# A change to a kernel

A Trainium2 kernel in raw Bass. Each change is traced through the code before it is run; then its result is given, and at the end why.

## The inputs

From the reference program:

~~~python
D_MODEL = 1024
BATCH = 1
SEQ = 256
DEPTH = 2
DEC_BATCH = 8
DEC_SEQ = 1
PAST_LEN = 2048
PAGE_SIZE = 128
N_HEADS = 8
HEAD_K = D_MODEL // N_HEADS
HEAD_V = D_MODEL // N_HEADS
CHUNK = 32
CONV_W = 3
D_FF = 7 * D_MODEL // 2
N_EXPERTS = 8
TOP_K = 2
N_EVEN = (DEPTH + 1) // 2
N_ODD = DEPTH // 2
EPS = 1e-6
kernel_name = "hgrn2_shortconv_moe_hybrid_step"
F32 = jnp.float32
_drawn_inputs = setup_inputs
def setup_inputs(seed: int = 0) -> dict:
    key = jax.random.key(seed)
    ks = jax.random.split(key, 20)
    n = lambda k, s, sc: jax.random.normal(k, s, F32) * sc
    D = D_MODEL
    return {
        "x_prompt": n(ks[0], (BATCH, SEQ, D), 1.0),
        "x_sample": n(ks[1], (DEC_BATCH, DEC_SEQ, D), 1.0),
        "state_hgrn": n(ks[2], (DEC_BATCH, N_EVEN, N_HEADS, HEAD_K, HEAD_V), 0.5),
        "state_conv": n(ks[3], (DEC_BATCH, N_ODD, CONV_W - 1, D), 1.0),
        "norm_mix": 1.0 + n(ks[4], (DEPTH, D), 0.02),
        "norm_ffn": 1.0 + n(ks[5], (DEPTH, D), 0.02),
        "norm_final": 1.0 + n(ks[6], (D,), 0.02),
        "hgrn_w_in": n(ks[7], (N_EVEN, D, 4 * D), D ** -0.5),
        "hgrn_lb": n(ks[8], (DEPTH + 1, D), 0.1),
        "hgrn_g_norm": 1.0 + n(ks[9], (N_EVEN, D), 0.02),
        "hgrn_w_out": n(ks[10], (N_EVEN, D, D), D ** -0.5),
        "conv_w_in": n(ks[11], (N_ODD, D, 3 * D), D ** -0.5),
        "conv_w": n(ks[12], (N_ODD, CONV_W, D), CONV_W ** -0.5),
        "conv_w_out": n(ks[13], (N_ODD, D, D), D ** -0.5),
        "ffn_w1": n(ks[14], (N_EVEN, D, D_FF), D ** -0.5),
        "ffn_w3": n(ks[15], (N_EVEN, D, D_FF), D ** -0.5),
        "ffn_w2": n(ks[16], (N_EVEN, D_FF, D), D_FF ** -0.5),
        "moe_router": n(ks[17], (N_ODD, D, N_EXPERTS), D ** -0.5),
        "moe_w1": n(ks[18], (N_ODD, N_EXPERTS, D, D_FF), D ** -0.5),
        "moe_w3": n(jax.random.fold_in(ks[19], 0), (N_ODD, N_EXPERTS, D, D_FF), D ** -0.5),
        "moe_w2": n(jax.random.fold_in(ks[19], 1), (N_ODD, N_EXPERTS, D_FF, D), D_FF ** -0.5),
    }
def setup_inputs(seed=0):
    import zlib
    import numpy as np
    out = dict(_drawn_inputs(seed))
    spreads = {}
    factors = {}
    for name, (base, spread) in spreads.items():
        noise = np.random.default_rng([zlib.crc32(name.encode()), seed]).standard_normal(out[name].shape)
        drawn = base * np.exp(spread * noise) if base else spread * noise
        out[name] = __import__('jax').numpy.asarray(drawn.astype(out[name].dtype))
    for name, factor in factors.items():
        out[name] = (out[name] * factor).astype(out[name].dtype)
    return out
~~~

## The kernel

This version passes the check below. Parts that the changes do not touch are left out, as marked.

~~~python
from contextlib import ExitStack
import concourse.bass as bass
from concourse import mybir
ALU = mybir.AluOpType
ACT = mybir.ActivationFunctionType
AX = mybir.AxisListType
F32 = mybir.dt.float32
F32R = mybir.dt.float32r
BF16 = mybir.dt.bfloat16
I32 = mybir.dt.int32
P = 128
EPS = 1e-6
# ... lines 13 to 17 left out
def build(nc, x_prompt, x_sample, state_hgrn, state_conv, norm_mix, norm_ffn, norm_final,
# ... lines 19 to 21 left out
    D = x_prompt.shape[2]
# ... lines 23 to 25 left out
    DT = D // P
# ... lines 27 to 33 left out
    FB = FF // FW
    E = moe_router.shape[2]
# ... lines 36 to 44 left out
    SLOTS = 3 * P
# ... lines 46 to 50 left out
    with ExitStack() as ctx:
# ... lines 52 to 76 left out
        before = keep("before", [P, P])
# ... lines 78 to 101 left out
        (xrows, vrows, brows), _ = region(
            R0, ("xrows", [P, TT, D], F32), ("vrows", [NV, P], F32), ("brows", [2 * B, D], F32))
# ... lines 104 to 128 left out
        (zeros,), o = region(R0 + 6 * size([P, 4, T], F32), ("zeros", [P, 2 * D], F32))
        assert o <= Z1
        UE = 2 + TP + 3 * B
        (zc, ue, yc, cg, cgr), o = region(
            R0, ("zc", [P, 2 * DT, T], F32), ("ue", [P, DT, UE], F32),
            ("yc", [P, DT, UE - 2], F32), ("cg", [P, DT, 2 + B], F32), ("cgr", [2 + B, D], F32))
        assert o <= N0
        conv_end = o
        (xr,), o = region(xh_at, ("xr", [P, TT, D], F32))
        assert o <= xh_at + 2 * size([P, DT, T], F32)
        (ybuf, gfin), o = region(xn_at, ("ybuf", [P, D], F32), ("gfin", [P, D], F32))
        assert o <= xh_at
        (xs, xgh, xgl, xg, hs, hx, hth, htl), o = region(
            R0, ("xs", [P, TT, D], F32), ("xgh", [P, DT, P], F32R), ("xgl", [P, DT, P], F32R),
            ("xg", [P, D], F32), ("hs", [P, FW], F32), ("hx", [P, FW], F32),
# ... lines 144 to 154 left out
        (gffn,), _ = region(W2_AT + 2 * size([P, PW], F32R), ("gffn", [P, D], F32))
        (back1, back2, yrows), _ = region(raw_at, ("back1", [P, TT, D], F32),
                                          ("back2", [P, TT, D], F32), ("yrows", [P, TT, D], F32))
        xg_rows = nc.dram_tensor("xg_rows", (E * SLOTS, D), F32).ap()
        y_rows = nc.dram_tensor("y_rows", (E * SLOTS, D), F32).ap()
        FILL = E * SLOTS // (FB - 1)
        assert FILL * (FB - 1) == E * SLOTS and FILL % (2 * P) == 0
# ... lines 162 to 167 left out
        def sem(name):
            if name not in sems:
                sems[name] = ctx.enter_context(nc.semaphore(name))
            return sems[name]
# ... lines 172 to 202 left out
        raw_loaded = [sem(f"raw_loaded{i}") for i in range(RAW)]
        hi_done, lo_done, used = sem("hi_done"), sem("lo_done"), sem("pieces_used")
        block = ctx.enter_context(nc.Block())
        def out_state(sp, h):
            sp.wait_ge(sem("state_new"), h + 1)
            sp.wait_ge(sem("state_read"), h + 1)
            sp.dma_start(hgrn_sample[:, 0, h].rearrange("b k v -> k b v"), st_of(h)
                         ).then_inc(sem(f"state_out{h % 4}"), 16)
        def jobs(eng, head, body):
            head(0, 0, 0)
            with eng.Fori(0, E - 1) as e:
                body(e, e, e * SLOTS, True)
            body(E - 1, E - 1, (E - 1) * SLOTS, False)
            more = eng.value_load(flag[0:1, NS:NS + 1], min_val=0, max_val=1)
            with eng.If(more > 0):
                count = eng.alloc_register("jobs_done")
                eng.reg_mov(count, E)
                with eng.Fori(1, 3) as c:
                    with eng.Fori(0, E) as e:
                        col = c * E + e
                        here = eng.value_load(flag[0:1, bass.ds(col, 1)], min_val=0, max_val=1)
                        with eng.If(here > 0):
                            k = eng.snap(count, min_val=E, max_val=3 * E)
                            head(k, e, e * SLOTS + c * P)
                            body(k, e, e * SLOTS + c * P, False)
                            eng.reg_add(count, count, 1)
                            eng.nop()
                        eng.end_ifs()
                        eng.nop()
            eng.end_ifs()
        @block.sync
        def _(sp):
            def chunk(n, src, slot=None):
                if slot is None:
                    slot = n % RAW
                if not isinstance(n, int) or n >= RAW:
                    sp.wait_ge(lo_done, n * 2 - (2 * RAW - 2))
                k, w = src.shape[1], src.shape[2]
                dst = raw[:, slot, :].rearrange("p (k w) -> p k w", k=k)
                sp.dma_start(dst, src).then_inc(raw_loaded[slot], 16)
            sp.dma_start(xrows[:, 0:BLK, :], x_prompt[0].rearrange("(b p) d -> p b d", p=P)
                         ).then_inc(sem("x_loaded"), 16)
            sp.dma_start(xrows[0:B, BLK, :], x_sample[:, 0, :]).then_inc(sem("x_loaded"), 16)
            for src, row in ((norm_mix, 0), (norm_ffn, 16), (norm_final, 32), (hgrn_lb, 40),
                             (hgrn_g_norm, 64), (conv_w[0], 72)):
                if len(src.shape) == 1:
                    v, n = src.rearrange("(a q) -> a q", q=P), 8
                else:
                    v, n = src.rearrange("r (a q) -> (r a) q", q=P), 8 * src.shape[0]
                sp.dma_start(vrows[row:row + n, :], v).then_inc(sem("small_loaded"), 16)
            sp.dma_start(brows[:, :], state_conv.rearrange("b o r d -> (b o r) d")
                         ).then_inc(sem("small_loaded"), 16)
            sp.dma_start(router[:, :, :], kp(moe_router[0])).then_inc(sem("small_loaded"), 16)
            for c in range(8):
                n = IN_ORDER[c]
                chunk(C_IN + c, kp(hgrn_w_in[0])[:, :, FW * n:FW * (n + 1)])
            for c in range(2):
                chunk(C_OUT + c, kp(hgrn_w_out[0])[:, :, FW * c:FW * (c + 1)])
            chunk(C_FFN, kp(ffn_w1[0])[:, :, 0:FW])
            def in_state(h):
                if h >= 4:
                    sp.wait_ge(sem(f"state_out{h % 4}"), 16)
                if h == 0:
                    sp.wait_ge(sem("q2_ready"), 2)
                if h == 2:
                    sp.wait_ge(sem("turned1"), 1)
                    sp.wait_ge(sem("padded"), 2)
                if h == 3:
                    sp.wait_ge(sem("o_mm"), 1)
                if h == 7:
                    sp.wait_ge(sem("d_mm"), 2 * BLK)
                sp.dma_start(st_of(h), state_hgrn[:, 0, h].rearrange("b k v -> k b v")
                             ).then_inc(sem(f"state_in{h % 4}"), 16)
            for h in range(4):
                in_state(h)
            out_state(sp, 0)
            for h in range(1, 4):
                out_state(sp, h)
                in_state(h + 3)
            in_state(7)
# ... lines 283 to 300 stand in the diff
                chunk(C_CIN + c, kp(conv_w_in[0])[:, :, FW * n:FW * (n + 1)])
            for c in range(2):
                chunk(C_COUT + c, kp(conv_w_out[0])[:, :, FW * c:FW * (c + 1)])
            def expert(w, e, k0, kn):
                tiles = w.shape[2] // P
                return w[0].rearrange("e (k p) n -> p (e k) n", p=P)[:, bass.ds(e * tiles + k0, kn), :]
            def rows_in(k, row):
                sp.wait_ge(sem("xg_turned"), k)
                sp.dma_start(xg[:, :], xg_rows[bass.ds(row, P), :]).then_inc(sem("xg_loaded"), 16)
            def head(k, e, row):
                n = k * JOB + C_MOE
                if not isinstance(k, int):
                    rows_in(k, row)
                chunk(n, expert(moe_w1, e, 0, DT)[:, :, 0:FW], 0)
                chunk(n + 1, expert(moe_w3, e, 0, DT)[:, :, 0:FW], 1)
            def body(k, e, row, ahead):
                n = k * JOB + C_MOE
                with sp.Fori(0, FB - 1) as i:
                    m = n + i * 3 + 2
                    cols = bass.ds(i * FW + FW, FW)
                    chunk(m, expert(moe_w1, e, 0, DT)[:, :, cols], 2)
                    chunk(m + 1, expert(moe_w3, e, 0, DT)[:, :, cols], 0)
                    chunk(m + 2, expert(moe_w2, e, i * 4, 4), 1)
                if ahead:
                    rows_in(k + 1, row + SLOTS)
                    chunk(n + (JOB - 1), expert(moe_w1, e + 1, 0, DT)[:, :, 0:FW], 2)
                    chunk(n + JOB, expert(moe_w3, e + 1, 0, DT)[:, :, 0:FW], 0)
                    chunk(n + (JOB + 1), expert(moe_w2, e, 4 * (FB - 1), 4), 1)
                else:
                    chunk(n + (JOB - 1), expert(moe_w2, e, 4 * (FB - 1), 4), 2)
                if not isinstance(k, int):
                    return
                sp.wait_ge(sem("flags"), 1)
            jobs(sp, head, body)
            for t in range(BLK):
                sp.wait_ge(sem(f"y_rows{t}"), 1)
                sp.dma_start(y_prompt[0, P * t:P * (t + 1), :], yrows[:, t, :]).then_inc(sem("stored"), 16)
            sp.wait_ge(sem(f"y_rows{BLK}"), 1)
            sp.dma_start(y_sample[:, 0, :], yrows[0:B, BLK, :]).then_inc(sem("stored"), 16)
            sp.wait_ge(sem("stored"), 16 * TT)
            for i in range(4):
                sp.wait_ge(sem(f"state_out{i}"), 32)
            sp.wait_ge(sem("prompt_state_out"), 32)
            sp.wait_ge(sem("conv_out"), 48)
        @block.gpsimd
        def _(pool):
            g = nc.gpsimd
            made = sem("pool_made")
            g.memset(ident[:, :], 0.0).then_inc(made, 1)
            g.memset(ones[:, :], 1.0).then_inc(made, 1)
            g.memset(causal[:, :], 1.0).then_inc(made, 1)
            g.memset(before[:, :], 1.0).then_inc(made, 1)
            g.memset(eps[:, :], EPS).then_inc(made, 1)
            g.iota(iota[:, :], [[1, P]], base=0, channel_multiplier=0,
                   allow_small_or_imprecise_dtypes=True).then_inc(made, 1)
            pool.wait_ge(made, 6)
            g.affine_select(out=ident[:, :], in_=ident[:, :], compare_op=ALU.not_equal, fill=1.0,
                            base=0, pattern=[[-1, P]], channel_multiplier=1).then_inc(made, 1)
            c3 = causal[:, :].rearrange("p (c t) -> p c t", t=CH)
            g.affine_select(out=causal[:, :], in_=causal[:, :], compare_op=ALU.is_ge, fill=0.0,
                            base=0, pattern=[[1, P]], channel_multiplier=-1).then_inc(made, 1)
            g.affine_select(out=before[:, :], in_=before[:, :], compare_op=ALU.is_gt, fill=0.0,
                            base=0, pattern=[[1, P]], channel_multiplier=-1).then_inc(made, 1)
            pool.wait_ge(made, 9)
            g.affine_select(out=c3, in_=c3, compare_op=ALU.is_ge, fill=0.0,
                            base=0, pattern=[[-CH, CPB], [0, CH]], channel_multiplier=1
                            ).then_inc(sem("consts"), 1)
            g.memset(pb[:, :, :], 0.0).then_inc(sem("pb_cleared"), 1)
            pool.wait_ge(sem("banded"), 1)
            pool.wait_ge(sem("kv_low"), 2)
            pool.wait_ge(sem("turned1"), 1)
            for u in range(2 * DT):
                h, j = u // 2, u % 2
                if u >= 2:
                    pool.wait_ge(sem("outer_mm"), u - 1)
                g.tensor_tensor(vbd[:, j, :, :],
                                vs[:, h, :].bitcast(F32).unsqueeze(1).to_broadcast([BR, 4, P]),
                                band[:, 4 * j:4 * j + 4].unsqueeze(2).to_broadcast([BR, 4, P]),
                                ALU.mult).then_inc(sem("vbd_ready"), 1)
# ... lines 380 to 385 stand in the diff
                pool.wait_ge(sem("xs_ready"), t + 1)
                for choice in range(2):
                    g.indirect_dma_start(
                        out=xg_rows[:, :],
                        out_offset=bass.IndirectOffsetOnAxis(ap=idx[0:rows[t], choice, t:t + 1], axis=0),
                        in_=xs[0:rows[t], t, :], in_offset=None).then_inc(sem("dispatched"), 16)
            pool.wait_ge(sem("dispatched"), 2 * TT * 16)
            g.dma_start(xg[:, :], xg_rows[0:P, :]).then_inc(sem("first_rows_loaded"), 16)
            pool.wait_ge(sem("all_stored"), 1)
            for t in range(TT):
                for choice, dst in ((0, back1), (1, back2)):
                    g.indirect_dma_start(
                        out=dst[0:rows[t], t, :], out_offset=None, in_=y_rows[:, :],
                        in_offset=bass.IndirectOffsetOnAxis(ap=idx[0:rows[t], choice, t:t + 1], axis=0)
                        ).then_inc(sem(f"returned{t}"), 16)
        @block.scalar
        def _(act):
            a = nc.scalar
            emitted = [0]
            def hi(p, slot, half, buf):
                n3 = (p // 2) // RAW + 1 if isinstance(p, int) else None
                if n3 is not None:
                    act.wait_ge(raw_loaded[slot], 16 * n3)
                    if p >= SPLIT:
                        act.wait_ge(used, p - SPLIT + 1)
                a.activation(whi[:, buf, :], raw[:, slot, PW * half:PW * (half + 1)],
                             ACT.Copy).then_inc(hi_done, 1)
            def split_to(p):
                while emitted[0] < p:
                    q = emitted[0]
                    hi(q, (q // 2) % RAW, q % 2, q % SPLIT)
                    emitted[0] += 1
            def step(p):
                split_to(p + 1 + AHEAD)
                act.wait_ge(used, p + 1)
            def squares(which, j):
                act.wait_ge(sem("x_ready_" + which), j + 1)
                a.activation(squares_of(which)[0][:, 4 * j:4 * j + 4, :], xT[:, 4 * j:4 * j + 4, :], ACT.Square
                             ).then_inc(sem("sq_" + which), 1)
            def high_half(which, j):
                act.wait_ge(sem("xn_" + which), 4 * j + 4)
                a.activation(xh[:, 4 * j:4 * j + 4, :], xn[:, 4 * j:4 * j + 4, :], ACT.Copy
                             ).then_inc(sem("xh_" + which), 1)
            def root(which):
                act.wait_ge(sem("ss_done_" + which), 1)
                a.activation(rs[:, :], ss_bank(which)[:, 0:T], ACT.Sqrt, bias=eps[:, :],
                             scale=1.0 / D).then_inc(sem("rs_" + which), 1)
            act.wait_ge(sem("x_turned"), 1)
            a.activation(xT[:, 0:4, :], quad("x0")[:, :, 0:T], ACT.Copy).then_inc(sem("x_ready_half"), 1)
            act.wait_ge(sem("x_ready_half"), 1)
            act.sem_inc(let_go("x0"), 2)
            act.wait_ge(sem("vec_turned"), 1)
            a.activation(vecs[:, :], quad("vec")[:, 0, 0:NV], ACT.Copy).then_inc(sem("vecs_copied"), 1)
            a.activation(bufT[:, :, :, :].rearrange("p d b r -> p (d b r)"),
                         quad("vec")[:, 1, 0:2 * B * DT], ACT.Copy).then_inc(sem("vecs_copied"), 1)
            act.wait_ge(sem("vecs_copied"), 2)
            act.sem_inc(let_go("vec"), 2)
            split_to(1)
            high_half("mix0", 0)
            high_half("mix0", 1)
            squares("mix0", 0)
            squares("mix0", 1)
            split_to(1 + AHEAD)
            root("mix0")
            act.wait_ge(sem("lb_shifted"), 1)
            a.activation(lbs[:, 0:3, :], lbs[:, 0:3, :], ACT.Exp).then_inc(sem("lb_exp"), 1)
            def values(g):
                act.wait_ge(sem(f"turned{g}"), 1)
                if g:
                    act.wait_ge(sem("o_mm"), g)
                a.activation(vtok[:, :, :, :].rearrange("p b h v -> p b (h v)"),
                             quad(f"t{g}")[:, 0:2, :], ACT.Copy).then_inc(sem("vtok_ready"), 1)
                act.wait_ge(sem("vtok_ready"), g + 1)
                act.sem_inc(let_go(f"t{g}"), 1)
            def heads_out(g):
                act.wait_ge(sem("o_mm"), g + 1)
                for b in range(BLK):
                    a.activation(oT[:, 4 * g:4 * g + 4, P * b:P * (b + 1)],
                                 quad(f"o{g}")[:, b, :].rearrange("p (h t) -> p h t", h=4), ACT.Copy
                                 ).then_inc(sem("o_copied"), 1)
# ... lines 466 to 579 left out
            act.dma_start(gffn[:, :], norm_ffn[1:2, :].to_broadcast([P, D])).then_inc(sem("gffn_loaded"), 16)
# ... lines 581 to 631 left out
            a.activation(tk[:, 10, :], tk[:, 9, :], ACT.Sqrt, bias=eps[:, :], scale=1.0 / D
# ... lines 633 to 640 left out
            act.dma_start(gfin[:, :], norm_final[None, :].to_broadcast([P, D])).then_inc(sem("gfin_loaded"), 16)
# ... lines 642 to 658 left out
            def body(k, e, row, ahead):
# ... lines 660 to 694 left out
                act.dma_start(y_rows[bass.ds(row, P), :], ybuf[:, :]).then_inc(sem("y_stored"), 16)
# ... lines 696 to 699 left out
            for t in range(TT):
# ... lines 701 to 705 left out
                a.activation(tk[0:r, 12, t:t + 1], tk[0:r, 12, t:t + 1], ACT.Sqrt, bias=eps[0:r, :],
                             scale=1.0 / D).then_inc(sem("rt_final"), 1)
        @block.vector
        def _(dve):
# ... lines 710 to 749 left out
            rstd4 = rstd[:, :].unsqueeze(1).to_broadcast([P, 4, T])
# ... lines 751 to 809 left out
            def keys_queries(j):
# ... lines 811 to 815 left out
                then(v.tensor_tensor(
                    chunks(half(zf, j), 1, NC), chunks(half(zq, j), 1, NC),
                    half(plast, j)[:, :, 0:NC - 1].unsqueeze(3).to_broadcast([P, 4, NC - 1, CH]),
                    ALU.mult))
                dve.sem_inc(sem("q2_ready"), 1)
            def keys_scores(g):
# ... lines 822 to 829 left out
                then(v.tensor_tensor(
                    amask[:, :, :, :].rearrange("p b h t -> p (b h) t"),
                    quad(f"a{g}")[:, 0:2, :].rearrange("p b (h t) -> p (b h) t", h=4),
                    causal[:, :].unsqueeze(1).to_broadcast([P, BLK * 4, P]), ALU.mult))
# ... lines 834 to 896 left out
            then(v.tensor_tensor(router[:, :, :], router[:, :, :],
                                 vecs[:, VN["ffn1"]:VN["ffn1"] + DT].unsqueeze(2).to_broadcast([P, DT, E]),
# ... lines 899 to 943 left out
            for t_, src in ((kpad, kk), (vpad, z[:, 2 * DT:3 * DT, :])):
                v.tensor_copy(t_[:, :, :].rearrange("p h (i c) -> p h i c", c=32)[:, :, :, 0:B],
                              src[:, :, TP:T].unsqueeze(2).to_broadcast([P, DT, 3, B])
                              ).then_inc(sem("padded"), 1)
            keys_scores(1)
            for n, (t_, r0, bank) in enumerate(((ks, 64, 0), (vs, 32, 2))):
# ... lines 950 to 977 left out
                step(p + 1)
                then(v.tensor_tensor(xT[:, 4 * c:4 * c + 4, :], xT[:, 4 * c:4 * c + 4, :],
                                     quad(name)[:, :, 0:T], ALU.add))
                dve.sem_inc(let_go(name), 2)
            for c in range(2):
                add_quad(f"out{c}", c, 2 * (C_OUT + c))
                half_ready("ffn0", c)
                if c == 0:
                    step(2 * C_OUT + 2)
                low_half("ffn0", c)
                add_squares("ffn0", c)
            root_inverse("ffn0")
            P0 = 2 * C_FFN
            split_to(P0 + 4)
            def lo_rel(base, reg):
                n = base // 2
                dve.wait_ge(hi_done, reg * 6 + (base + 1))
                lo_ins(n % RAW, base % 2, whi[:, base % SPLIT, :], wlo[:, base % SPLIT, :])
            def ffn_scale(b, last):
                dve.wait_ge(used, last)
                if not isinstance(b, int) or b >= 1:
                    dve.wait_ge(sem("fx_ready"), b)
                v.tensor_tensor(fs[:, :, :], QA[:, :, 0:T], rstd4, ALU.mult
                                ).then_inc(sem("h1_scaled"), 1)
            def ffn_mul(b, last):
                dve.wait_ge(used, last)
                if not isinstance(b, int) or b >= 1:
                    dve.wait_ge(sem("fl_ready"), b)
                v.tensor_tensor(fx[:, :, :], QB[:, :, 0:T], rstd4, ALU.mult
                                ).then_inc(sem("h3_scaled"), 1)
                dve.wait_ge(sem("fs_ready"), b + 1)
                dve.wait_ge(sem("h3_scaled"), b + 1)
                v.tensor_tensor(fx[:, :, :], fx[:, :, :], fs[:, :, :], ALU.mult
                                ).then_inc(sem("fx_ready"), 1)
            def ffn_low(b, fh=fh, fl=fl):
                dve.wait_ge(sem("fh_ready"), b + 1)
                v.tensor_tensor(fl[:, :, :], fx[:, :, :], fh[:, :, :].bitcast(F32), ALU.subtract
                                ).then_inc(sem("fl_ready"), 1)
            def ffn_add(b, j, last):
                if j == 0:
                    dve.wait_ge(sem("w2_half"), b + 1)
                else:
                    dve.wait_ge(used, last)
                v.tensor_tensor(xT[:, 4 * j:4 * j + 4, :], xT[:, 4 * j:4 * j + 4, :],
                                (QA, QB)[j][:, :, 0:T], ALU.add).then_inc(sem("x_added"), 1)
            dve.sem_inc(sem("x_added"), 2)
            ffn_scale(0, P0 + 2)
            dve.wait_ge(sem("h1_scaled"), 1)
            dve.sem_inc(let_go("up0"), 2)
            split_to(P0 + 6)
            ffn_mul(0, P0 + 4)
            dve.sem_inc(let_go("up1"), 2)
            ffn_low(0)
            b0 = P0 + 4
            def ffn_block(i, last):
                lo_rel(b0 + 2, i)
                lo_rel(b0 + 3, i)
                ffn_scale(i + 1, i * 6 + (b0 + 2))
                lo_rel(b0 + 4, i)
                lo_rel(b0 + 5, i)
                ffn_mul(i + 1, i * 6 + (b0 + 4))
                if last:
                    ffn_low(i + 1, fh_last, fl_last)
                lo_rel(b0 + 6, i)
                ffn_add(i, 0, None)
                lo_rel(b0 + 7, i)
                ffn_add(i, 1, i * 6 + (b0 + 6))
                if not last:
                    ffn_low(i + 1)
            with dve.Fori(0, FB - 2) as i:
                ffn_block(i, False)
            ffn_block(FB - 2, True)
            emitted[0] = P0 + 4 + 6 * (FB - 1) + 2
            for j in range(2):
                ffn_add(FB - 1, j, P0 + 4 + 6 * (FB - 1) + 2)
                dve.wait_ge(sem("x_added"), 2 * FB + 1 + j)
                half_ready("mix1", j)
                low_half("mix1", j)
                add_squares("mix1", j)
                split_to(2 * C_CIN + 1 + j)
            root_inverse("mix1")
            S0 = 2 + TP
            ues = ue[:, :, S0:UE].rearrange("p d (b r) -> p d b r", r=3)
            v.memset(ue[:, :, 0:2], 0.0).then_inc(sem("ue_ready"), 1)
            v.tensor_copy(ues[:, :, :, 0:2], bufT[:, :, :, :]).then_inc(sem("ue_ready"), 1)
            zb, zcc = zc[:, 0:DT, :], zc[:, DT:2 * DT, :]
            n = UE - 2
            dve.wait_ge(sem("zero_filled"), 32 * (FB - 1))
            for c in range(6):
                p = 2 * (C_CIN + c)
                step(p)
                step(p + 1)
                kind, j = c // 2, c % 2
                ds = slice(4 * j, 4 * j + 4)
                name = f"cin{c}"
                if kind == 0:
                    then(v.tensor_tensor(zcc[:, ds, :], quad(name)[:, :, 0:T], rstd4, ALU.mult))
                    dve.sem_inc(let_go(name), 2)
                    then(v.tensor_tensor(zcc[:, ds, :], zcc[:, ds, :], rstd4, ALU.mult))
                elif kind == 1:
                    dve.wait_ge(sem("ue_ready"), 2)
                    v.tensor_tensor(ue[:, ds, 2:S0], zcc[:, ds, 0:TP], quad(name)[:, :, 0:TP],
                                    ALU.mult).then_inc(sem("ue_ready"), 1)
                    v.tensor_tensor(ues[:, ds, :, 2], zcc[:, ds, TP:T], quad(name)[:, :, TP:T],
                                    ALU.mult).then_inc(sem("ue_ready"), 1)
                    dve.wait_ge(sem("ue_ready"), 2 * j + 4)
                    dve.sem_inc(let_go(name), 2)
                    for d in range(4 * j, 4 * j + 4):
                        v.tensor_scalar(yc[:, d, :], ue[:, d, 0:n], vec("cw0", d), None, ALU.mult
                                        ).then_inc(sem("yc0"), 1)
                    for tap in (1, 2):
                        for d in range(4 * j, 4 * j + 4):
                            dve.wait_ge(sem(f"yc{tap - 1}"), d + 1)
                            v.scalar_tensor_tensor(out=yc[:, d, :], in0=ue[:, d, tap:tap + n],
                                                   scalar=vec(f"cw{tap}", d), in1=yc[:, d, :],
                                                   op0=ALU.mult, op1=ALU.add
                                                   ).then_inc(sem(f"yc{tap}"), 1)
                    dve.wait_ge(sem("yc2"), 4 * j + 4)
                    v.tensor_tensor(zb[:, ds, 0:TP], yc[:, ds, 0:TP], rstd4[:, :, 0:TP], ALU.mult
                                    ).then_inc(sem("ycr"), 1)
                    v.tensor_tensor(zb[:, ds, TP:T], yc[:, ds, S0:UE - 2:3], rstd4[:, :, TP:T],
                                    ALU.mult).then_inc(sem("ycr"), 1)
                    if j == 1:
                        v.tensor_copy(cg[:, :, 0:2], ue[:, :, TP:S0]).then_inc(sem("cg_ready"), 1)
                        v.tensor_copy(cg[:, :, 2:2 + B], ues[:, :, :, 2]).then_inc(sem("cg_ready"), 1)
                else:
                    dve.wait_ge(sem("ycr"), 2 * j + 2)
                    v.tensor_tensor(xn[:, ds, :], zb[:, ds, :], quad(name)[:, :, 0:T], ALU.mult
                                    ).then_inc(sem("by"), 2)
                    dve.wait_ge(sem("by"), 2 * j + 2)
                    dve.sem_inc(let_go(name), 2)
                    if j == 0:
                        step(p + 2)
                    low_half("cout", j)
            for c in range(2):
                if c == 0:
                    step(2 * C_COUT)
                    step(2 * C_COUT + 1)
                else:
                    split_to(2 * C_MOE)
                    dve.wait_ge(used, 2 * C_COUT + 4)
                then(v.tensor_tensor(xT[:, 4 * c:4 * c + 4, :], xT[:, 4 * c:4 * c + 4, :],
                                     quad(f"cout{c}")[:, :, 0:T], ALU.add))
                dve.sem_inc(let_go(f"cout{c}"), 2)
                dve.sem_inc(sem("x_ready_ffn1"), 1)
                if c == 0:
                    dve.wait_ge(hi_done, 2 * C_MOE + 1)
                    lo_ins(0, 0, *bufs(0))
                    dve.wait_ge(sem("conv_out"), 48)
                    dve.wait_ge(sem("prompt_state_out"), 32)
                    v.memset(tk[:, 9:11, :], 0.5).then_inc(sem("rt_cleared"), 1)
                    then(v.memset(lg[:, :, :], 0.0))
                    then(v.tensor_scalar(iote[:, :], iota[:, 0:E], -1.0, float(E), ALU.mult, ALU.add))
                    then(v.tensor_scalar(base[:, :], iota[:, 0:E], float(SLOTS), None, ALU.mult))
                    then(v.tensor_copy(before_bf[:, :], before[:, :]))
                    then(v.tensor_copy(ones_bf[:, :], ones[:, :]))
            dve.wait_ge(sem("lg_mm"), 1)
            then(v.tensor_copy(lg[:, 0:BLK, :], quad("route")[:, 0, 0:BLK * E].rearrange(
                "p (t e) -> p t e", e=E)))
            then(v.tensor_copy(lg[0:B, BLK, :], quad("route")[0:B, 0, BLK * E:TT * E]))
            def bc(t):
                return t.unsqueeze(2).to_broadcast([P, TT, E])
            iob = iote[:, :].unsqueeze(1).to_broadcast([P, TT, E])
            for n, oh in ((0, oh1), (1, oh2)):
                then(v.tensor_reduce(tk[:, n, :], lg[:, :, :], AX.X, ALU.max))
                then(v.tensor_tensor(wt[:, :, :], lg[:, :, :], bc(tk[:, n, :]), ALU.is_equal))
                then(v.tensor_tensor(wt[:, :, :], wt[:, :, :], iob, ALU.mult))
                then(v.tensor_reduce(tk[:, 2, :], wt[:, :, :], AX.X, ALU.max))
                then(v.tensor_tensor(oh[:, :, :], wt[:, :, :], bc(tk[:, 2, :]), ALU.is_equal))
                if n == 0:
                    then(v.scalar_tensor_tensor(out=lg[:, :, :], in0=oh[:, :, :], scalar=-3e38,
# ... lines 1149 to 1166 left out
            then(v.tensor_tensor(sel[:, :, :], rk, base[:, :].unsqueeze(1).to_broadcast([P, TT, E]),
# ... lines 1168 to 1267 left out
            for t in range(TT):
# ... lines 1269 to 1271 left out
                v.scalar_tensor_tensor(out=yrows[0:r, t, :], in0=back1[0:r, t, :],
                                       scalar=tk[0:r, 13, t:t + 1], in1=gfin[0:r, :],
                                       op0=ALU.mult, op1=ALU.mult).then_inc(sem(f"y_rows{t}"), 1)
        @block.tensor
        def _(pe):
# ... lines 1277 to 1454 left out
            def down(base, b, reg, fh=fh, fl=fl):
                pe.wait_ge(lo_done, base + 2 if reg is None else reg * 6 + (base + 2))
                pe.wait_ge(sem("fl_ready"), b + 1)
                for j in range(2):
                    for d in range(4):
                        for k in range(4):
                            c = (k % 2) * D + (4 * j + d) * P
# ... lines 1462 to 1571 left out
            def body(k, e, row, ahead):
# ... lines 1573 to 1578 left out
                def down_m(nth, q, reg, begin, last):
                    pe.wait_ge(sem("htl_ready"), nth + 1)
                    for half in range(2):
                        piece(k, q + half, reg)
                        high, low = bufs(q + half)
                        for c in range(2):
                            f = 2 * half + c
                            for j in range(2):
                                w = slice(D * c + 512 * j, D * c + 512 * (j + 1))
# ... lines 1588 to 1631 left out
def kernel(**inputs):
# ... lines 1633 to 1642 left out
    for i, shape in enumerate(_OUTS):
# ... lines 1644 to 1647 left out
~~~

## The check

Each version is built for the chip and then run in the instruction-level simulator with its race detector on. The run must end, and the outputs must be finite and agree with the reference within bounds. A version can fail by a data race, a semaphore race, a deadlock, NaN or inf, wrong values, a read of memory that it has not written, or a refusal by the build. The simulator fills memory that was never written with NaN and refuses most reads of bytes that still belong to an earlier tile. The race detector takes semaphore waits and drains, with what follows from them, as order. Queue order serves between TensorE's matmuls and transposes, except in the row-tile case below; on another engine it does not order a compute instruction's write after an earlier compute instruction's read, whatever the distance. It also counts as data races, when nothing orders them, two engines on one PSUM bank and 32-partition quadrant, reads included; two matmuls from different row tiles of one tiling mode into one bank and quadrant; and two Pool instructions in which different Q7 cores both read or both write the same 16 partitions, the cores being counted from each operand's start partition. A wait on an engine's compute instruction covers its earlier compute instructions. Most reads of SBUF or PSUM bytes last written under another tensor's name are refused, padding included.

## Change 1, to the kernel above

~~~diff
--- before.py
+++ after.py
@@ -283,18 +283,11 @@
             for h in range(4, DT):
                 out_state(sp, h)
             chunk(C_FFN + 1, kp(ffn_w3[0])[:, :, 0:FW])
-            def zero_rows(dst, i):
-                sp.dma_start(dst[bass.ds(i * FILL, FILL), :].rearrange("(p r s) n -> p r (s n)", p=P, s=2),
-                             zeros[:, :].unsqueeze(1).to_broadcast([P, FILL // P // 2, 2 * D])
-                             ).then_inc(sem("zero_filled"), 16)
-            sp.wait_ge(sem("zeros_made"), 1)
             with sp.Fori(0, FB - 1) as i:
                 n = i * 3 + (C_FFN + 2)
                 chunk(n, kp(ffn_w1[0])[:, :, bass.ds(i * FW + FW, FW)], (C_FFN + 2) % RAW)
-                zero_rows(xg_rows, i)
                 chunk(n + 1, kp(ffn_w3[0])[:, :, bass.ds(i * FW + FW, FW)], (C_FFN + 3) % RAW)
                 chunk(n + 2, kp(ffn_w2[0])[:, bass.ds(i * 4, 4), :], (C_FFN + 4) % RAW)
-                zero_rows(y_rows, i)
             chunk(C_FFN + 3 * FB - 1, kp(ffn_w2[0])[:, 4 * (FB - 1):4 * FB, :])
             for c in range(6):
                 n = CIN_ORDER[c]
@@ -380,6 +373,13 @@
             pool.wait_ge(sem("xh_out"), 2)
             pool.wait_ge(sem("xl_out"), 2)
             g.memset(zeros[:, :], 0.0).then_inc(sem("zeros_made"), 1)
+            pool.wait_ge(sem("zeros_made"), 1)
+            for i in range(FB - 1):
+                for n, dst in enumerate((xg_rows, y_rows)):
+                    g.dma_start(dst[FILL * i:FILL * (i + 1), :].rearrange("(p r s) n -> p r (s n)", p=P, s=2),
+                                zeros[:, :].unsqueeze(1).to_broadcast([P, FILL // P // 2, 2 * D])
+                                ).then_inc(sem("zero_filled"), 16)
+                    pool.wait_ge(sem("zero_filled"), 16 * (2 * i + n + 1))
             pool.wait_ge(sem("zero_filled"), 32 * (FB - 1))
             pool.wait_ge(sem("idx_ready"), 1)
             for t in range(TT):
~~~

### Trace

1. The diff, hunk by hunk.
- Hunk 1, sync queue: removes `zero_rows`, `sp.wait_ge(sem("zeros_made"), 1)` and the two zero fills per trip, of `xg_rows` and `y_rows`. The weight chunks stay.
- Hunk 2, Pool queue, after the `zeros` memset: adds a wait on `zeros_made`, then `FB - 1` trips of two DMAs from `zeros`. Each adds 16 to `zero_filled` and is followed by a wait.

2. Shapes. `hgrn_w_in` has 4096 columns in 8 chunks of `FW`, so FW = 512 and FB = 3584/512 = 7. `E*SLOTS` = 8*384 = 3072, and FILL = 3072/6 = 512. The slice `dst[512*i:512*(i+1), :]` viewed as `p r (s n)` with s=2 is [128, 2, 2048]. The source is [128, 2, 2048] by broadcast, since FILL//P//2 = 2. Trip 0 covers rows 0 to 511, trip 3 rows 1536 to 2047, trip 5 rows 2560 to 3071. Both DRAM tensors are fully covered. The DMA does not transpose, so the Pool queue may issue it, and a source may repeat.

3. Semaphore values. Could a wait be met by other increments? Trip 0 waits for 16 and then 32; trip 3 for 112 and 128; trip 5 for 176 and 192. Each DMA is issued only after the previous one reached its full count, so no partial count mixes. The following `pool.wait_ge(sem("zero_filled"), 32 * (FB - 1))` and DVE's wait are both for 192, the final total. This suspicion closes.

4. Deadlock. Pool reaches the fills after `xh_out` 2 and `xl_out` 2, waits that already preceded the memset. Each new wait needs only Pool's own memset or DMA. Sync loses a wait and gains none. Its chunks use `lo_done`, which does not depend on the fills. DVE's wait for 192 needs only Pool's progress. No cycle shows.

5. The write of `zeros` before its read: the memset increments `zeros_made`, and `pool.wait_ge(sem("zeros_made"), 1)` comes before the first DMA. Closed. In DRAM, the scatter into `xg_rows` follows the wait for 192 on the same queue. Sync's later `rows_in` goes through `xg_turned`, which belongs to the job pipeline fed by `first_rows_loaded`, itself issued after `dispatched`. The ACT stores to `y_rows` belong to those jobs too; their own waits are among the lines left out.

6. Reuse of the bytes of `zeros`. What writes there next, and under which wait? `zeros` starts at R0 + 6*size([P,4,T]). T = TP + B = 256 + 8 = 264, so one such block is 4*264*4 = 4224 bytes and the start is R0 + 25344. Its length is 2048*4 = 8192, so it ends at R0 + 33536.
The conv region starts at R0. `zc` is 16*264*4 = 16896 bytes. `ue` has UE = 2 + 256 + 24 = 282 and is 8*282*4 = 9024 bytes, from R0 + 16896 to R0 + 25920. `yc` starts at R0 + 25920. All these sizes are multiples of 32, so padding to 32 moves nothing. `ue` therefore shares R0 + 25344 to R0 + 25920 with `zeros`, and `yc` overlaps it as well.

7. DVE's writes there, in order. `v.memset(ue[:, :, 0:2], 0.0)` for d = 7 starts at 16896 + 7*1128 = 24792, below 25344: clear. `v.tensor_copy(ues[:, :, :, 0:2], bufT[:, :, :, :])` writes columns from S0 = 258. For d = 7 this starts at 24792 + 1032 = 25824 and runs within 25920, inside `zeros`. For d = 6 it starts at 23664 + 1032 = 24696: clear. So the last d of the copy overwrites elements 120 to 142 or so of `zeros`.
That copy stands before `dve.wait_ge(sem("zero_filled"), 32 * (FB - 1))`. The wait protects the `yc` writes and the later `ue` writes in the `cin` loop, but not this copy.

8. Did anything order the copy after the fills earlier? The sync queue issued all twelve fills before `chunk(C_FFN + 3 * FB - 1, ...)` and before the `C_CIN` chunks. DVE passes `split_to(2 * C_CIN + 1 + j)` before the copy; with `lo_rel`, this ties it through `hi_done` to ACT's `raw_loaded` waits on those later sync DMAs. If a wait on a later DMA of one queue covers the earlier ones, as the check says of an engine's instructions, the copy was covered. The Trainium skill's DMA page warns that completion is not FIFO per issuing engine, so on silicon this was thin cover, but it is the only visible link. After the change the fills are on Pool's queue, and the sync chunks carry nothing about them.

9. Does another printed chain reach from Pool's fills to that copy? After the fills Pool waits for `idx_ready` and then dispatches, which is later than the conv stage. Pool's earlier signals (`vbd_ready`, `zeros_made`) precede the fills. The printed DVE FFN loop waits on `used`, `hi_done`, `fh_ready`, `fs_ready`, `w2_half` and its own counters, none of them incremented by a fill. Some ACT and PE lines are left out and cannot be consulted. On the printed lines, the Pool DMA's read of `zeros` and DVE's copy into `ue` are unordered.

10. Timing. Each fill is 2 MiB, twelve are 24 MiB, and they run one at a time beside 42 MiB of FFN weights. They would probably end before the FFN does, so values would probably stay zero. Order, however, rests on waits, not on likely duration. The first memset of `ue` and the `zc` writes (below R0 + 16896) remain clear.

11. Weighing. Shapes, counts, DRAM coverage and progress hold. The one open place is the `ues` copy over bytes of `zeros`, issued before the wait for 192, with the sync-queue link gone. The forecast is a data race between the Pool fill DMA's read and DVE's write. It stays uncertain because an unprinted wait could order it.

Verdict before the run: it fails with a data race (chance of passing: 30 in 100).

### Result

The version failed with a data race.

~~~text
RaceCondition: Single-core race (core 0)
WRITE(ue_102) without proper synchronization with prior op READ(zeros_100) that updates zero_filled to 192, but this WRITE only waited on zero_filled >= 0. The prior op is SDMA packets on SWDGE queue 0 (qPoolDynamic) engines 0,1,2,3,4,5,6,7,8,9,10,11,12,13,14,15 (#11 on engine 0).
Prior Instruction I-695 :  PL DMACopy wait:S[zero_filled]>=176 out=[dt.float32@y_rows_set+2621440:[[2048, 256], [1, 1], [1, 2048]]] in=[dt.float32@zeros_100_set:[[2048, 128], [0, 2], [1, 2048]]] queue=qPoolDynamic mode=Copy oob_is_err=True cce_op=AluOpType.bypass single_packet=False ant_dge_precooked=False  update:S[zero_filled]+=16
Current Instruction I-2369 : DVE TensorCopy out=[dt.float32@ue_102_set+258:[[2256, 128], [282, 8], [3, 8], [1, 2]]] in=[dt.float32@bufT_64_set:[[128, 128], [1, 128]]]  update:S[ue_ready]++1
~~~

## Trying a fix

Steps 7 and 8 found it: WRITE(ue_102), the DVE TensorCopy I-2369 from `bufT`, precedes the `zero_filled` wait, while I-695, Pool's last fill, reads zeros_100 and raises the count to 192. DVE's existing wait for 192 must stand before the `ue` writes.

~~~diff
--- before.py
+++ after.py
@@ -1059,9 +1059,9 @@
             S0 = 2 + TP
             ues = ue[:, :, S0:UE].rearrange("p d (b r) -> p d b r", r=3)
+            dve.wait_ge(sem("zero_filled"), 32 * (FB - 1))
             v.memset(ue[:, :, 0:2], 0.0).then_inc(sem("ue_ready"), 1)
             v.tensor_copy(ues[:, :, :, 0:2], bufT[:, :, :, :]).then_inc(sem("ue_ready"), 1)
             zb, zcc = zc[:, 0:DT, :], zc[:, DT:2 * DT, :]
             n = UE - 2
-            dve.wait_ge(sem("zero_filled"), 32 * (FB - 1))
             for c in range(6):
                 p = 2 * (C_CIN + c)
~~~

The wait for 192 now precedes both first `ue` writes and still covers the `yc` writes. All twelve fills have then landed, since each was issued after the previous count. Pool needs nothing from DVE's conv stage to finish them, so no deadlock shows. The remaining risk is an unprinted access to the bytes of `zeros`, or to the DRAM rows, that leaned on the old sync order. The DRAM users appear to follow `first_rows_loaded`, so passing is likely. Chance of passing: 88 in 100.

The patched version passed the check.

The run confirms that the order now suffices for the check; the patched version was not run on a chip. The patch cures the fault and keeps all fills on Pool's queue. It also makes the memset wait for the fills. "must stand before the `ue` writes" is too wide: the memset's last block starts at 24792, below 25344, so of the two writes that the patch puts behind the wait only the copy needed it. "appear to follow `first_rows_loaded`" guessed at left-out lines.

## Why change 1 failed

The rule comes from the check: a compute engine's write after a read by another engine's DMA needs a wait that orders it, and `ue` reuses bytes of `zeros`. In the passing kernel the fills went out on the sync queue before later weight chunks; ACT awaits the `raw_loaded` counts of its pieces before it raises `hi_done`, and DVE awaits `hi_done` in `lo_rel`; likely that was the cover.

On a chip nothing orders the copy after the fill in the failing version either, but whether the fill would still be running, or an output would change, is not run.

The trace in hindsight. The forecast was right, and by the real cause. Steps 6, 7 and 9 decided it. Step 8 is false in "on silicon this was thin cover": the old link needed only a read of `zeros` to come before a later chunk's write, and within one queue of one engine a later packet's write comes after an earlier packet's read. Fill and chunk both span 128 partitions, hence all 16 engines, so the old link covered it. Step 4 is too strong in "which does not depend on the fills": DVE's wait for 192 stands before most of its low-half work on the `C_CIN` pieces, which later sync chunks await through `lo_done`; there is still no cycle, since the fills need none of it. Step 10's timing is a guess. Step 9 left unprinted waits open; the message settles that none ordered the pair. The patched version passed with the wait for 192 moved ahead of the copy, so no second fault was hidden from the check.

To carry over. When DMAs move from one issuing queue to another, list the later compute writes that reuse their source bytes, and check that a wait, directly on their semaphore or through a chain of waits, or a drain that covers these DMAs, still orders each of those writes after the moved DMAs' reads, since cover from later DMAs on the old queue is lost.
